# Interleaving the PE matmuls of two array halves in the RWKV chunk preparation and the chunk step, with explicit queue order

A Trainium2 kernel in Tile, reviewed for correctness before it was run.

## The reference

~~~python
import jax, jax.numpy as jnp
from jax import lax
import numpy as np
D_MODEL = 1024
BATCH = 1
SEQ = 1024
DEPTH = 1
RWKV_HEADS = 8
RWKV_HEAD_DIM = 64
RWKV_WIDTH = RWKV_HEADS * RWKV_HEAD_DIM
DECAY_LORA = 64
ICLR_LORA = 64
GATE_LORA = 160
RWKV_GN_EPS = 64e-5
L2_EPS = 1e-12
ATT_HEADS = 8
ATT_HEAD_DIM = 64
ATT_WIDTH = ATT_HEADS * ATT_HEAD_DIM
IDX_HEADS = 8
IDX_DIM = 64
TOPK_MAX = 256
Q_BLOCK = 128
ROPE_THETA = 10000.0
N_BRANCH = 2
BRANCH_WIDTH = RWKV_WIDTH
FFN_HIDDEN = 4 * D_MODEL
NORM_EPS = 1e-6
RWKV_IN_SIZES = (RWKV_WIDTH, RWKV_WIDTH, RWKV_WIDTH, DECAY_LORA, ICLR_LORA, GATE_LORA)
RWKV_IN = 3 * RWKV_WIDTH + DECAY_LORA + ICLR_LORA + GATE_LORA
DSA_IN_SIZES = (ATT_WIDTH, ATT_HEAD_DIM, ATT_HEAD_DIM, IDX_HEADS * IDX_DIM, IDX_DIM, IDX_HEADS)
DSA_IN = ATT_WIDTH + 2 * ATT_HEAD_DIM + IDX_HEADS * IDX_DIM + IDX_DIM + IDX_HEADS
GATE_IN = N_BRANCH * D_MODEL
N_IN = RWKV_IN + DSA_IN + GATE_IN
kernel_name = "hybrid_rwkv7_dsa_gated_block"
def split_cols(z, sizes):
    idx = np.cumsum(sizes)[:-1].tolist()
    return jnp.split(z, idx, axis=-1)
def rms_norm(x, g):
    xf = x.astype(jnp.float32)
    y = xf * lax.rsqrt(jnp.mean(xf * xf, axis=-1, keepdims=True) + NORM_EPS)
    return (y * g.astype(jnp.float32)).astype(x.dtype)
def rope_tables(T, d):
    inv = 1.0 / (ROPE_THETA ** (jnp.arange(0, d, 2, dtype=jnp.float32) / d))
    ang = jnp.arange(T, dtype=jnp.float32)[:, None] * inv[None, :]
    return jnp.cos(ang), jnp.sin(ang)
def apply_rope(x, cos, sin):
    d2 = x.shape[-1] // 2
    shape = (1, x.shape[1]) + (1,) * (x.ndim - 3) + (d2,)
    c = cos.reshape(shape)
    s = sin.reshape(shape)
    xf = x.astype(jnp.float32)
    x1, x2 = xf[..., :d2], xf[..., d2:]
    return jnp.concatenate([x1 * c - x2 * s, x2 * c + x1 * s], axis=-1).astype(x.dtype)
def token_shift(z, mu):
    prev = jnp.pad(z[:, :-1], ((0, 0), (1, 0), (0, 0)))
    return z + (prev - z) * mu
def rwkv7_mix(z, mu, decay_bias, w_decay_up, iclr_bias, w_iclr_up, w_gate_up,
              k_k, k_a, r_k, gn_w, gn_b):
    B, T, _ = z.shape
    H, N = RWKV_HEADS, RWKV_HEAD_DIM
    f32 = jnp.float32
    z = token_shift(z, mu)
    r, k, v, wd, ad, gd = split_cols(z, RWKV_IN_SIZES)
    w_log = -jax.nn.softplus(-(decay_bias + jnp.tanh(wd) @ w_decay_up)) - 0.5
    decay = jnp.exp(-jnp.exp(w_log.astype(f32)))
    iclr = jax.nn.sigmoid(iclr_bias + ad @ w_iclr_up)
    gate = jax.nn.sigmoid(gd) @ w_gate_up
    heads = lambda t: t.reshape(B, T, H, N).astype(f32)
    kk = heads(k * k_k)
    kk = kk / jnp.maximum(jnp.sqrt(jnp.sum(kk * kk, axis=-1, keepdims=True)), L2_EPS)
    k = k * (1.0 + (iclr - 1.0) * k_a)
    r_h, k_h, v_h, w_h, a_h = heads(r), heads(k), heads(v), heads(decay), heads(iclr)
    a_vec = -kk
    b_vec = kk * a_h
    def step(S, inp):
        r_t, w_t, k_t, v_t, a_t, b_t = inp
        sa = jnp.einsum('bhvk,bhk->bhv', S, a_t)
        S = (S * w_t[:, :, None, :] + sa[..., None] * b_t[:, :, None, :]
             + v_t[..., None] * k_t[:, :, None, :])
        return S, jnp.einsum('bhvk,bhk->bhv', S, r_t)
    tm = lambda t: jnp.moveaxis(t, 1, 0)
    S0 = jnp.zeros((B, H, N, N), f32)
    _, y = lax.scan(step, S0, (tm(r_h), tm(w_h), tm(k_h), tm(v_h), tm(a_vec), tm(b_vec)))
    y = jnp.moveaxis(y, 0, 1)
    mean = jnp.mean(y, axis=-1, keepdims=True)
    var = jnp.mean(jnp.square(y - mean), axis=-1, keepdims=True)
    y = ((y - mean) * lax.rsqrt(var + RWKV_GN_EPS) * gn_w.astype(f32).reshape(H, N)
         + gn_b.astype(f32).reshape(H, N))
    bonus = jnp.sum(r_h * k_h * r_k.astype(f32).reshape(H, N), axis=-1, keepdims=True) * v_h
    y = (y + bonus).reshape(B, T, RWKV_WIDTH)
    return (y * gate).astype(z.dtype)
def dsa_mix(z, cos, sin):
    B, T, _ = z.shape
    f32 = jnp.float32
    q, k, v, qi, ki, wi = split_cols(z, DSA_IN_SIZES)
    q = apply_rope(q.reshape(B, T, ATT_HEADS, ATT_HEAD_DIM), cos, sin)
    k = apply_rope(k, cos, sin)
    qi = apply_rope(qi.reshape(B, T, IDX_HEADS, IDX_DIM), cos, sin)
    ki = apply_rope(ki, cos, sin)
    wi = wi * (IDX_HEADS ** -0.5 * IDX_DIM ** -0.5)
    topk = min(TOPK_MAX, T // 4)
    nb = T // Q_BLOCK
    blocks = lambda t: jnp.moveaxis(t.reshape((B, nb, Q_BLOCK) + t.shape[2:]), 1, 0)
    key_pos = jnp.arange(T)
    gather = jax.vmap(lambda tab, i: tab[i])
    def one_block(args):
        q_b, qi_b, wi_b, qpos = args
        logits = jnp.einsum('bqhd,bsd->bqhs', qi_b, ki)
        score = jnp.einsum('bqh,bqhs->bqs', wi_b, jax.nn.relu(logits)).astype(f32)
        causal = key_pos[None, :] <= qpos[:, None]
        score = jnp.where(causal[None], score, -jnp.inf)
        _, idx = lax.top_k(score, topk)
        k_sel = gather(k, idx)
        v_sel = gather(v, idx)
        valid = idx <= qpos[None, :, None]
        s = jnp.einsum('bqhd,bqkd->bqhk', q_b, k_sel).astype(f32) * (ATT_HEAD_DIM ** -0.5)
        s = jnp.where(valid[:, :, None, :], s, -jnp.inf)
        p = jax.nn.softmax(s, axis=-1).astype(v_sel.dtype)
        return jnp.einsum('bqhk,bqkd->bqhd', p, v_sel)
    pos_blocks = jnp.arange(T).reshape(nb, Q_BLOCK)
    o = lax.map(one_block, (blocks(q), blocks(qi), blocks(wi), pos_blocks))
    return jnp.moveaxis(o, 0, 1).reshape(B, T, ATT_WIDTH)
def setup_inputs(seed: int = 0) -> dict:
    key = jax.random.key(seed)
    ks = jax.random.split(key, 20)
    f32 = jnp.float32
    L = DEPTH
    nrm = lambda k, shape, scale: jax.random.normal(k, shape, f32) * scale
    return {
        "x": nrm(ks[0], (BATCH, SEQ, D_MODEL), 1.0),
        "g_mix": 1.0 + nrm(ks[1], (L, D_MODEL), 0.02),
        "w_in": nrm(ks[2], (L, D_MODEL, N_IN), D_MODEL ** -0.5),
        "mu_shift": jax.random.uniform(ks[3], (L, RWKV_IN), f32),
        "decay_bias": jax.random.uniform(ks[4], (L, RWKV_WIDTH), f32, -6.0, 1.0),
        "w_decay_up": nrm(ks[5], (L, DECAY_LORA, RWKV_WIDTH), 0.5 * DECAY_LORA ** -0.5),
        "iclr_bias": nrm(ks[6], (L, RWKV_WIDTH), 0.5),
        "w_iclr_up": nrm(ks[7], (L, ICLR_LORA, RWKV_WIDTH), ICLR_LORA ** -0.5),
        "w_gate_up": nrm(ks[8], (L, GATE_LORA, RWKV_WIDTH), GATE_LORA ** -0.5),
        "k_k": 0.85 + nrm(ks[9], (L, RWKV_WIDTH), 0.02),
        "k_a": 1.0 + nrm(ks[10], (L, RWKV_WIDTH), 0.02),
        "r_k": nrm(ks[11], (L, RWKV_WIDTH), 0.1),
        "gn_w": 1.0 + nrm(ks[12], (L, RWKV_WIDTH), 0.02),
        "gn_b": nrm(ks[13], (L, RWKV_WIDTH), 0.01),
        "w_branch": nrm(ks[14], (L, N_BRANCH, BRANCH_WIDTH, D_MODEL), BRANCH_WIDTH ** -0.5),
        "w_out": nrm(ks[15], (L, D_MODEL, D_MODEL), D_MODEL ** -0.5),
        "g_ffn": 1.0 + nrm(ks[16], (L, D_MODEL), 0.02),
        "w_ffn_up": nrm(ks[17], (L, D_MODEL, FFN_HIDDEN), D_MODEL ** -0.5),
        "w_ffn_down": nrm(ks[18], (L, FFN_HIDDEN, D_MODEL), FFN_HIDDEN ** -0.5),
        "g_final": 1.0 + nrm(ks[19], (D_MODEL,), 0.02),
    }
def reference(x, g_mix, w_in, mu_shift, decay_bias, w_decay_up, iclr_bias, w_iclr_up,
              w_gate_up, k_k, k_a, r_k, gn_w, gn_b, w_branch, w_out, g_ffn,
              w_ffn_up, w_ffn_down, g_final):
    B, T, D = x.shape
    cos, sin = rope_tables(T, ATT_HEAD_DIM)
    for l in range(DEPTH):
        h = rms_norm(x, g_mix[l])
        z = h @ w_in[l]
        z_rwkv, z_dsa, z_gate = split_cols(z, (RWKV_IN, DSA_IN, GATE_IN))
        y_a = rwkv7_mix(z_rwkv, mu_shift[l], decay_bias[l], w_decay_up[l], iclr_bias[l],
                        w_iclr_up[l], w_gate_up[l], k_k[l], k_a[l], r_k[l], gn_w[l], gn_b[l])
        y_b = dsa_mix(z_dsa, cos, sin)
        branch = jnp.stack([y_a, y_b], axis=2)
        proj = jnp.einsum('btnc,ncd->btnd', branch, w_branch[l])
        gates = jax.nn.sigmoid(z_gate.reshape(B, T, N_BRANCH, D))
        merged = jnp.sum(gates * proj, axis=2)
        x = x + merged @ w_out[l]
        h2 = rms_norm(x, g_ffn[l])
        x = x + jnp.square(jax.nn.relu(h2 @ w_ffn_up[l])) @ w_ffn_down[l]
    return rms_norm(x, g_final)
_first_inputs = setup_inputs
def setup_inputs(seed=0):
    import zlib
    import numpy as np
    out = dict(_first_inputs(seed))
    spreads = {}
    factors = {'g_mix': 3.64,
     'w_decay_up': 7.239,
     'k_k': 64.0,
     'k_a': 7.765,
     'gn_w': 64.0,
     'gn_b': 64.0,
     'g_ffn': 20.227,
     'g_final': 8.092}
    for name, (base, spread) in spreads.items():
        noise = np.random.default_rng([zlib.crc32(name.encode()), seed]).standard_normal(out[name].shape)
        drawn = base * np.exp(spread * noise) if base else spread * noise
        out[name] = __import__('jax').numpy.asarray(drawn.astype(out[name].dtype))
    for name, factor in factors.items():
        out[name] = (out[name] * factor).astype(out[name].dtype)
    return out
_drawn_inputs = setup_inputs
def setup_inputs(seed=0):
    import zlib
    import numpy as np
    out = dict(_drawn_inputs(seed))
    spreads = {}
    factors = {'k_k': 200.0, 'gn_w': 10.57, 'gn_b': 19.749, 'g_final': 23.355, 'g_ffn': 2.836}
    for name, (base, spread) in spreads.items():
        noise = np.random.default_rng([zlib.crc32(name.encode()), seed]).standard_normal(out[name].shape)
        drawn = base * np.exp(spread * noise) if base else spread * noise
        out[name] = __import__('jax').numpy.asarray(drawn.astype(out[name].dtype))
    for name, factor in factors.items():
        out[name] = (out[name] * factor).astype(out[name].dtype)
    return out
~~~

## The kernel before

This version passed the check below.

Parts that the change does not touch are left out, as marked.

~~~python
from contextlib import ExitStack
import numpy as np
import concourse.bass as bass
import concourse.tile as tile
from concourse import mybir
from concourse._compat import with_exitstack
F32 = mybir.dt.float32
F32R = mybir.dt.float32r
I32 = mybir.dt.int32
I16 = mybir.dt.int16
BF16 = mybir.dt.bfloat16
AF = mybir.ActivationFunctionType
OP = mybir.AluOpType
AX = mybir.AxisListType
T = 1024
D = 1024
H = 8
N = 64
RW = 512
P = 128
C = 64
NCH = T // C
GC = 4
NG = NCH // GC
GT = GC * C
NB = T // P
TOPK = 256
FF = 4096
DEC = float(np.exp(-0.5))
NEG = -3.0e38
BIG = 1.0e30
PE_WINDOW = 32
FILL = [8, 2, 40, 3, 6, 22]
AHEAD = [6, 6, 6, 0, 0, 0, 0, 0, 1, 1, 0, 10]
FIN_LAG = 5
ATT_WINDOW = 12
N2 = 2
FIL3 = [2, 3, 4, 4, 3, 4, 2, 4, 5, 3, 3, 5]
SPL = [7]
FP = [0, 1, 2, 3]
XL = [[0, 1], [2, 3], [4, 5, 6, 7]]
OV = 0
GL = 2
QA = [1, 6]
QB = [2, 6]
QV = [1, 1]
LO = [0, 1, 2]
QF = 8
SCF = [0, 0, 1, 1, 0, 0, 0, 1]
RIN = [114, 5, 4, 4, 4, 4, 4, 4, 4]
SELECT = [([3, 4, 5], True), ([2, 6, 7], False)]
C_DSA = 1824
C_GATE = 3048
PR = dict(mu=0, dbias=14, ibias=18, kk=22, ka=26, rk=30, gnw=34, gnb=38, gmix=42, gffn=50, mu_tail=58)
NPR = 59
# ... lines 56 to 85 left out
def hybrid_block(ctx: ExitStack, tc: tile.TileContext, a, out, dbg=None, stop=99):
    nc = tc.nc
    dbg = dbg or {}
    PSUM = bass.MemoryType.PSUM
    const = ctx.enter_context(tc.tile_pool(name="const", bufs=1))
    base = ctx.enter_context(tc.tile_pool(name="base", bufs=1))
    dram = ctx.enter_context(tc.tile_pool(name="dram", bufs=1, space=bass.MemoryType.DRAM))
    ps_stack = ExitStack()
    psm_ = [ps_stack.enter_context(tc.tile_pool(name="psm", bufs=4, space=PSUM))]
    psd = ps_stack.enter_context(tc.tile_pool(name="psd", bufs=2, space=PSUM))
    psa_stack = ExitStack()
    psa = [psa_stack.enter_context(tc.tile_pool(name="psa", bufs=1, space=PSUM))]
    def acc():
        return psa[0].tile([P, 1024], F32, name="acc")
    def small():
        return psm_[0].tile([P, 512], F32, name="sm")
    def dense():
        return psd.tile([P, 512], F32, name="dn")
    x = a["x"][0]
    base.tile([P, 16], F32, name="pad", tag="pad0")
    h0_stack = ExitStack()
    hp = [h0_stack.enter_context(tc.tile_pool(name="hp0", bufs=1))]
    h1_stack = ExitStack()
    hp.append(h1_stack.enter_context(tc.tile_pool(name="hp1", bufs=1)))
    hT = [[hp[i].tile([P, 2, 512], F32R, name=f"hT{i}_{k}") for k in range(8)] for i in range(2)]
    xnp = ExitStack()
    xp = xnp.enter_context(tc.tile_pool(name="xnp", bufs=1))
    x_in = [xp.tile([P, D], F32, name=f"xt{t}") for t in range(NB)]
# ... lines 114 to 117 left out
    cst = const.tile([P, 4 * P + GT + 14], F32, name="cst")
    nc.sync.dma_start(cst, a["consts"])
    grow = base.tile([8, P], F32, name="grow", tag="ev", bufs=2)
    nc.sync.dma_start(grow, a["g_mix"][0].rearrange("(n p) -> n p", p=P))
    par = const.tile([P, 64], F32, name="par")
    x_load(XL[1])
    ident = cst[:, 0:128]
    gmask = cst[:, 128:256]
    hmask = cst[:, 256:384]
    cbias = cst[:, 384:512]
# ... lines 128 to 135 left out
    def rsqrt(v, n, tag, pool=base):
        y, b = [pool.tile([P, 8 if tag == "g" else 4], F32, name=nm, tag=nm + tag, bufs=2)[:, 0:n]
# ... lines 138 to 147 left out
        return y
    pe_hist, window = [], [ATT_WINDOW]
    def after(first, ins):
        tc.add_manual_dep(ins.ins, first.ins.name, mybir.DependencyInfo(
            mybir.DependencyClass.NoSync, mybir.DependencyReason.DATA), reason="order of a queue")
    def pe(ins):
        w = window[0]
        if len(pe_hist) >= w:
            after(pe_hist[-w], ins)
        pe_hist.append(ins)
        return ins
    def mm(*args, **kw):
        pe(nc.tensor.matmul(*args, **kw))
    def tr(*args):
        pe(nc.tensor.transpose(*args))
    def mm3y(ps, l, r, start, stop):
        mm(ps, l[0], r[0], start=start, stop=False)
        mm(ps, l[0], r[1], start=False, stop=False)
        mm(ps, l[1], r[0], start=False, stop=stop)
    def pull(gen, n):
        for _ in range(n):
            if next(gen, "end") == "end":
                return
    def split_tile(st, n, rows=P, eng=None, w=None):
        if w is None:
            w = base.tile([P, 2, 1024], F32R, name="w", tag="w", bufs=3)
# ... lines 174 to 178 left out
    def split_unit(src, dims, eng=None, room=None):
        st = base.tile([P, 1024], F32, name="st", tag="st", bufs=3)
# ... lines 181 to 189 left out
    def stream(units):
# ... lines 191 to 198 left out
        return rest()
    def mm3(ps, l, r, start, stop, shared=False):
        nc.tensor.matmul(ps, l[0], r[0], start=start, stop=False, skip_group_check=shared)
        nc.tensor.matmul(ps, l[0], r[1], start=False, stop=False, skip_group_check=shared)
        nc.tensor.matmul(ps, l[1], r[0], start=False, stop=stop, skip_group_check=shared)
    def ev4():
        return base.tile([P, 1024], F32, name="ev", tag="ev", bufs=2)
    def norm_transpose(get, hT, key, new, groups):
        for ts in groups:
# ... lines 208 to 210 left out
            ss = base.tile([P, 4], F32, name="ss4", tag="ss4", bufs=2)[:, 0:n]
# ... lines 212 to 219 left out
            for k in range(8):
                if k % per == 0:
                    ps = small()
                pv = ps[:, k % per * n * P:(k % per + 1) * n * P]
                for j in range(n):
                    nc.tensor.transpose(pv[:, j * P:(j + 1) * P], xs[j][:, k * P:(k + 1) * P], ident)
                g = pcol(key, k)
                hi = hT[half][k][:, 0, o:o + n * P]
# ... lines 228 to 231 left out
    def in_w(segs, eng=None):
        n = sum(w for _, w in segs)
        ws = []
        for kh in range(2):
            st = base.tile([P, 1024], F32, name="st", tag="st", bufs=3)
# ... lines 237 to 244 left out
    def in_a(weights, evac):
        n, ws = weights
        for half in range(2):
            z = ev4()
            for pr in range(2):
                ps = dense()
                for j in range(2):
                    t = 2 * pr + j
                    for k in range(8):
                        mm3(ps[:, j * 256:j * 256 + n], [hT[half][k][:, s_, t * P:(t + 1) * P] for s_ in range(2)],
                            [ws[k // 4][:, s_, k % 4, :] for s_ in range(2)],
                            start=(k == 0 and j == 0), stop=(k == 7), shared=True)
                nc.scalar.activation(z[:, pr * 512:(pr + 1) * 512].rearrange("p (t c) -> p t c", t=2)[:, :, 0:n],
                                     ps.rearrange("p (t c) -> p t c", t=2)[:, :, 0:n], AF.Copy)
            evac(half, z)
    kv_cols = [(C_DSA + 512, 128), (C_DSA + 1152, 72)]
    norm = norm_transpose(lambda t: x_in[t], hT, "gmix", lambda: xp.tile([P, D], F32, name="xn", tag="xn", bufs=4),
# ... lines 262 to 264 left out
    base.tile([P, 16], F32, name="pad", tag="pad1")
    x_load(XL[2])
    gp_ = small()
    nc.tensor.transpose(gp_[:, 0:8], grow, ident[0:8, 0:8])
    nc.vector.tensor_copy(par[:, PR["gmix"]:PR["gmix"] + 8], gp_[:, 0:8])
    pull(norm, 9)
    xnp.close()
    prow = base.tile([64, P], F32, name="prow", tag="st", bufs=3)
# ... lines 273 to 282 left out
    nc.sync.dma_start(prow[PR["mu_tail"]:PR["mu_tail"] + 1, 0:32], mu[1792:1824].rearrange("(n p) -> n p", n=1))
    pp = small()
    nc.tensor.transpose(pp[:, 0:64], prow, ident[0:64, 0:64])
    for c0, c1 in ((0, PR["gmix"]), (PR["gmix"] + 8, 64)):
        nc.vector.tensor_copy(par[:, c0:c1], pp[:, c0:c1])
    nkk = const.tile([P, 4], F32, name="nkk")
    nc.vector.tensor_scalar(nkk, par[:, PR["kk"]:PR["kk"] + 4], -1.0, None, op0=OP.mult)
    par1 = const.tile([P, 64], F32, name="par1")
    nc.vector.tensor_scalar(par1, par, -1.0, 1.0, op0=OP.mult, op1=OP.add)
    parh = const.tile([P, 8], F32, name="parh")
    nc.vector.tensor_scalar(parh, par[:, PR["dbias"]:PR["dbias"] + 8], 0.5, None, op0=OP.mult)
    dsa_stack = ExitStack()
    dsa = dsa_stack.enter_context(tc.tile_pool(name="dsa", bufs=1))
    def t4(name, dtype=F32):
        return dsa.tile([P, 1024], dtype, name=name, tag="t4", bufs=6)
    def t2(name, dtype=F32):
        return dsa.tile([P, RW], dtype, name=name, tag="t2", bufs=2)
    def big(name, dims, dtype=F32R):
        return dsa.tile([P] + dims, dtype, name=name, tag="big", bufs=2)
    q_dram = [dram.tile([T, RW], F32, name=f"qd{i}") for i in range(2)]
    kst0 = [dsa.tile([P, T], F32R, name=f"kst{s_}") for s_ in range(2)]
# ... lines 304 to 307 left out
    vs = dsa.tile([P, NB, 2 * N], F32R, name="vs")
    wis = dsa.tile([P, NB, H], F32, name="wis")
    def rope_apply(z, half, nh, room=None):
        if room is None:
            room = dsa.tile([P, 2, 1024], F32, name="rm", tag="room", bufs=2)
# ... lines 313 to 325 left out
    def evac_kv(half, z):
# ... lines 327 to 333 left out
        for g in range(2):
# ... lines 335 to 338 left out
            for s_ in range(2):
                ps = small()
                for t in range(4):
                    nc.tensor.transpose(ps[:, t * P:(t + 1) * P],
                                        hl[:, t, 2 * s_:2 * s_ + 2, :].bitcast(F32), ident)
                nc.scalar.activation(kst[g][s_][:, half * 512:(half + 1) * 512], ps, AF.Copy)
# ... lines 345 to 358 left out
    def q_stack(hl):
        qs = t4("qs", F32R)
        for g in range(2):
            ps = small()
            for j in range(4):
                nc.tensor.transpose(ps[:, j * P:(j + 1) * P],
                                    hl[:, 4 * g + j].rearrange("p s c -> p (s c)").bitcast(F32), ident)
            nc.scalar.activation(qs[:, g * 512:(g + 1) * 512], ps, AF.Copy)
        return qs.rearrange("p (h q) -> p h q", h=H)
    gz_dram = dram.tile([2, 8, P, T], F32, name="gzd")
    pj_dram = dram.tile([8, P, T], F32, name="pjd")
# ... lines 370 to 388 left out
    wq = in_w(cols[2])
    gate1 = gates(1, mm, stream(gate_units()))
    ahead = []
    def evac_last(half, z):
# ... lines 393 to 396 left out
    if "kst" in dbg:
        for g in range(2):
            for s_ in range(2):
                nc.sync.dma_start(dbg["kst"][g, s_], kst[g][s_].bitcast(F32))
    def scores(qs, h, g, n, new, mul=nc.tensor.matmul):
        ps = None
        for c0 in range(0, n, 512):
            c1 = min(n, c0 + 512)
            if c0 == 0 or new is small:
                ps, o = new(), c0
            for s_ in range(2):
                mul(ps[:, c0 - o:c1 - o], qs[:, h, :], kst[g][s_][:, c0:c1],
                    start=(s_ == 0), stop=(s_ == 1))
            if c1 == n or new is small:
                yield o, c1, ps[:, 0:c1 - o]
    sc = [dsa.tile([P, (b + 1) * P], F32, name=f"sc{b}") for b in range(NB)]
    nxt = None
    for b in range(NB):
        n = (b + 1) * P
        if (b + 1) * P > TOPK:
            qs = nxt if nxt else q_stack(ahead.pop(0))
            for h in range(H):
# ... lines 419 to 423 left out
                r = t4("rl")[:, 0:n]
                for c0, c1, ps in scores(qs, h, 1, n, small, mm):
                    nc.scalar.activation(r[:, c0:c1], ps, AF.Relu)
                if h == 0:
# ... lines 428 to 449 left out
    def key_room():
        t = dsa.tile([P, 2, 1024], F32R, name="room", tag="room", bufs=2)
        return t.rearrange("p s n -> p (s n)").bitcast(I16)
    def select(blocks, act=False):
# ... lines 454 to 456 left out
        def sm_(name, dtype=F32):
            return dsa.tile([P, m_], dtype, name=f"{name}{gi}")
        hi, lo = {}, {}
        room, o = None, 4096
        for b in reversed(blocks):
            n = (b + 1) * P
            if o + 2 * n > 4096:
                room, o = (key_room() if n > 384 else dsa.tile([P, 768], I16, name="room2")), 0
# ... lines 465 to 552 left out
    zd = dram.tile([4, P, 5, T], F32, name="zd")
    gt_dram = dram.tile([4, P, T], F32, name="gtd")
# ... lines 555 to 564 left out
    def shifted(c0, m, mkey, mi, fin):
        z = ev4()[0:m]
        last = base.tile([P, 1], F32, name="last", tag="last", bufs=2)[0:m]
# ... lines 568 to 583 left out
    def split_lr(z, n):
        w = dsa.tile([P, 2, 1024], F32R, name="lrt", tag="room", bufs=2)
# ... lines 586 to 588 left out
    def rwkv_in():
# ... lines 590 to 603 left out
        st = base.tile([P, 1024], F32, name="st", tag="st", bufs=3)
# ... lines 605 to 609 left out
        for which in range(2):
            for p in range(4):
                e = ev4()
                for hf in range(2):
                    ps = dense()
                    mm3y(ps, [up[:, s_, which * RW + p * P:which * RW + (p + 1) * P] for s_ in range(2)],
                         [lora[:, s_, hf * 512:(hf + 1) * 512] for s_ in range(2)], True, True)
                    nc.scalar.activation(e[:, hf * 512:(hf + 1) * 512], ps, AF.Tanh, bias=parh[:, 4 * which + p:4 * which + p + 1],
                                         scale=0.5)
# ... lines 619 to 626 left out
        st = base.tile([P, 1024], F32, name="st", tag="st", bufs=3)
# ... lines 628 to 631 left out
        for p in range(4):
            e = ev4()
            for hf in range(2):
                ps = dense()
                cs = slice(hf * 512, (hf + 1) * 512)
                mm3y(ps, [up[:, s_, p * P:(p + 1) * P] for s_ in range(2)], [g1[:, s_, cs] for s_ in range(2)],
                     True, False)
                mm3y(ps, [up[0:32, s_, RW + p * P:RW + (p + 1) * P] for s_ in range(2)],
                     [g2[0:32, s_, cs] for s_ in range(2)], False, True)
                nc.scalar.activation(e[:, cs], ps, AF.Copy)
                if hf:
# ... lines 643 to 645 left out
    yt_dram = dram.tile([2, 4, P, T], F32, name="ytd")
    A = {}
    def att_s(b, h):
        n = (b + 1) * P
        if h == 0:
            A[b] = dict(rs=dsa.tile([P, H], F32, name="rs", tag="rs", bufs=2),
                        mx=dsa.tile([P, H, 2], F32, name="mx", tag="mx", bufs=2))
# ... lines 653 to 662 left out
        A[b, h] = sm
        for _, _, ps in scores(A[b]["qs"], h, 0, n, acc, mm):
            nc.vector.tensor_tensor_reduce(sm, ps, sc[b], 1.0, NEG, op0=OP.add, op1=OP.max,
                                           accum_out=mx[:, h, 0:1])
# ... lines 667 to 671 left out
    def att_t(b, p):
        hi, lo = [big("pT", [NB, 2, P]) for _ in range(2)]
        A[b, "pT", p] = hi, lo
        for j0 in range(0, b + 1, 2):
            j1 = min(b + 1, j0 + 2)
            ps = small()
            pv = ps[:, 0:(j1 - j0) * 2 * P].rearrange("p (j e q) -> p j e q", e=2, q=P)
            for j in range(j0, j1):
# ... lines 680 to 683 left out
    def att_v(b, p):
# ... lines 685 to 687 left out
        yT = A[b]["yT"]
        ps = small()
        for j in range(b + 1):
            mm(ps[:, 0:2 * P], vs[:, j, :], hi[:, j].rearrange("p e q -> p (e q)"),
               start=(j == 0), stop=False, skip_group_check=True)
            mm(ps[0:64, 0:2 * P], vs[:, j, 0:N], lo[:, j].rearrange("p e q -> p (e q)"),
               start=False, stop=(j == b), skip_group_check=True)
        for e in range(2):
            r, q = slice(64 * e, 64 * e + 64), slice(e * P, (e + 1) * P)
            nc.scalar.activation(yT[r, p, :], ps[64:128, q], AF.Copy)
            nc.vector.tensor_tensor(yT[r, p, :], ps[0:64, q], yT[r, p, :], op=OP.add)
# ... lines 699 to 729 left out
    psa_c = ps_stack.enter_context(tc.tile_pool(name="psc", bufs=2, space=PSUM))
    def chps():
        return psa_c.tile([P, 512], F32, name="ch")
    rw_stack = ExitStack()
    rw = rw_stack.enter_context(tc.tile_pool(name="rw", bufs=1))
    def tmp(name, bufs):
        return rw.tile([P, GT], F32, name=name, tag=name, bufs=bufs)
    def c3(ap):
        return ap.rearrange("p (c t) -> p c t", c=GC)
    zb = rw.tile([P, C], BF16, name="zb")
    nc.gpsimd.memset(zb, 0.0)
    sbd = [rw.tile([P, 4, P], F32, name=f"sbd{i}") for i in range(2)]
    for i in range(2):
        nc.gpsimd.memset(sbd[i], 0.0)
    md = [dram.tile([2, GC, H, 32, 32], F32, name=f"md{g}") for g in range(NG)]
    mz = [dram.tile([3, 2, GC, H, 16, 16], F32, name=f"mz{g}") for g in range(NG)]
    mo = [dram.tile([2, GC, H, 16, 16], F32, name=f"mo{g}") for g in range(NG)]
    mp32 = [dram.tile([GC, H, 32, 32], F32, name=f"mq{g}") for g in range(NG)]
    bv_dram = dram.tile([4, P, T], F32, name="bvd")
    def prep(g, G):
        t0 = g * GT
        G["X"] = X = rw.tile([P, GC, 4, P], F32, name="X", tag="X", bufs=2)
        G["LT"] = LT = rw.tile([P, GC, H, 192], F32, name="LT", tag="LT", bufs=2)
        G["WV"] = WV = rw.tile([P, GC, H, N], F32, name="WV", tag="WV", bufs=2)
        G["pc"] = pc = rw.tile([P, GC, 4], F32, name="pc", tag="pc", bufs=2)
        G["sc"] = scl = rw.tile([P, GC, H], F32, name="scl", tag="scl", bufs=2)
        nc.gpsimd.memset(scl[64:128], 1.0)
        def elem(p):
            z = rw.tile([P, 4, GT], F32, name="zt", tag="zt", bufs=1)
            zv = rw.tile([P, GT], F32, name="zv", tag="zv", bufs=2)
# ... lines 760 to 762 left out
            L = tmp("L", 1)
            nc.vector.tensor_tensor_scan(L, rst, zs, 0.0, op0=OP.mult, op1=OP.add)
            Pt = rw.tile([P, GC, C + 1], F32, name="Pt", tag="Pt", bufs=2)
# ... lines 766 to 775 left out
            B = rw.tile([P, GC, P], F32, name="B", tag="B", bufs=2)
# ... lines 777 to 786 left out
        for p in range(4):
            zv, sq, rk, B = ahead
            if p < 3:
                ahead = elem(p + 1)
            ps = small()
            for c in range(GC):
                mm(ps[0:C, 2 * c:2 * c + 2], sq[:, c * C:(c + 1) * C], ind2, start=True, stop=True)
            sv = scl[0:C, :, 2 * p:2 * p + 2]
            nc.vector.tensor_scalar(sv, ps[0:C, 0:2 * GC].rearrange("p (c e) -> p c e", e=2), 1e-24, None, op0=OP.max)
            nc.vector.reciprocal(sv, sv)
            ps = small()
            for i in range(2):
                tr(ps[:, i * P:(i + 1) * P], zv[:, i * P:(i + 1) * P], ident)
            for c in range(GC):
                nc.scalar.activation(WV[64:128, c, 2 * p:2 * p + 2, :].rearrange("p h v -> p (h v)"),
                                     ps[64 * (c % 2):64 * (c % 2) + 64, (c // 2) * P:(c // 2 + 1) * P], AF.Copy)
            yield
            for e in range(2):
                r = slice(64 * e, 64 * e + 64)
                h = 2 * p + e
                ps = small()
                for c in range(GC):
                    mm(ps[:, c * P:(c + 1) * P], B[r, c, :], X[r, c, p, :], start=True, stop=True)
                for c in range(GC):
                    nc.vector.scalar_tensor_tensor(LT[:, c, h, 0:P], ps[:, c * P:(c + 1) * P], scl[:, c, h:h + 1],
                                                   gmask, op0=OP.mult, op1=OP.mult)
                yield
            ps = small()
            for c in range(GC):
                tr(ps[:, c * P:(c + 1) * P], B[:, c, :], ident)
            for c in range(GC):
                nc.vector.tensor_tensor(LT[:, c, 2 * p:2 * p + 2, P:P + C],
                                        ps[:, c * P:(c + 1) * P].rearrange("p (e n) -> p e n", e=2),
                                        scl[:, c, 2 * p:2 * p + 2].unsqueeze(2).to_broadcast([P, 2, C]), op=OP.mult)
            ps = small()
            mm(ps[:, 0:GT], hmask, rk, start=True, stop=True)
            bv = rw.tile([P, GT], F32, name="bv", tag="bv", bufs=1)
            nc.vector.tensor_tensor(bv, ps[:, 0:GT], zv, op=OP.mult)
            nc.sync.dma_start(bv_dram[p, :, t0:t0 + GT], bv)
            yield
    def invert(g, G):
        LT = G["LT"]
        for j in range(2):
            q = slice(32 * j, 32 * j + 32)
            nc.sync.dma_start(md[g][j].rearrange("c h s t -> s (c h) t"),
                              LT[q, :, :, q].rearrange("s c h t -> s (c h) t"))
        Z = rw.tile([P, 16, 16], F32, name="Z", tag="Z", bufs=1)
        for b in range(2):
            q = slice(16 * b, 16 * b + 16)
            nc.sync.dma_start(Z[64 * b:64 * b + 64], md[g][:, :, :, q, q].rearrange("j c h s t -> (j c h) s t"))
        A16 = rw.tile([P, 2 * GC, 16], F32, name="A16", tag="A16", bufs=1)
        for j in range(2):
            nc.sync.dma_start(mo[g][j].rearrange("c h s t -> s (c h) t"),
                              LT[32 * j:32 * j + 16, :, :, 32 * j + 16:32 * j + 32].rearrange("s c h t -> s (c h) t"))
        nc.sync.dma_start(A16, mo[g].rearrange("j c h s t -> (h s) (j c) t"))
        A32 = rw.tile([P, 2 * GC, 32], F32, name="A32", tag="m", bufs=1)
        nc.sync.dma_start(mp32[g].rearrange("c h s t -> s (c h) t"), LT[0:32, :, :, 32:64].rearrange("s c h t -> s (c h) t"))
        nc.sync.dma_start(A32, mp32[g].rearrange("c (e h) s t -> (h s) (c e) t", e=2))
        bd = rw.tile([P, 2 * GC, P], F32, name="bd", tag="bd", bufs=1)
# ... lines 846 to 850 left out
        def diag(h):
            return slice(32 * h, 32 * h + 32)
        def ce(ap):
            return ap.rearrange("p (c e) t -> p c e t", c=GC)
        spread(nc.gpsimd, bd, A16, ind8)
        Zt = rw.tile([P, 16, 16], F32, name="Zt", tag="Zt", bufs=1)
# ... lines 857 to 867 left out
        R16, P16 = [rw.tile([P, 2 * GC, 16], F32, name=nm, tag=nm, bufs=1) for nm in ("R16", "P16")]
        for dst, b in ((R16, 2), (P16, 1)):
            nc.sync.dma_start(dst, mz[g][b].rearrange("j c h s t -> (h s) (j c) t"))
        for j in range(2):
            for b in range(2):
                q = slice(32 * j + 16 * b, 32 * j + 16 * b + 16)
                nc.sync.dma_start(LT[q, :, :, q].rearrange("s c h t -> s (c h) t"),
                                  mz[g][b, j].rearrange("c h s t -> s (c h) t"))
        yield
        ps = small()
        for i in range(2 * GC):
            mm(ps[:, i * 16:(i + 1) * 16], bd[:, i, :], R16[:, i, :], start=True, stop=True)
        Q16 = rw.tile([P, 2 * GC, 16], F32, name="Q16", tag="A16", bufs=1)
        nc.scalar.activation(Q16.rearrange("p i t -> p (i t)"), ps[:, 0:2 * GC * 16], AF.Copy)
        bd2 = rw.tile([P, 2 * GC, P], F32, name="bd2", tag="zt", bufs=1)
# ... lines 883 to 885 left out
        for j in range(2):
            ps = small()
            for c in range(GC):
                mm(ps[0:16, c * P:(c + 1) * P], Q16[:, j * GC + c, :], bd2[:, j * GC + c, :], start=True, stop=True)
            nc.scalar.activation(LT[32 * j:32 * j + 16, :, :, 32 * j + 16:32 * j + 32],
                                 ps[0:16].rearrange("p (c h t) -> p c h t", c=GC, h=H), AF.Copy)
        R32, P32 = [rw.tile([P, 2 * GC, 32], F32, name=nm, tag=nm, bufs=1) for nm in ("R32", "P32")]
        for h in range(4):
            nc.scalar.activation(ce(P32[diag(h)]), LT[32:64, :, h:H:4, 32:64], AF.Copy)
        for h in range(4):
            nc.vector.transpose(ce(R32[diag(h)]), LT[0:32, :, h:H:4, 0:32])
        yield
        def four_heads(r):
            ps = small()
            for i in range(2 * GC):
                mm(ps[:, i * 32:(i + 1) * 32], bd[:, i, :], r[:, i, :], start=True, stop=True)
            return ps[:, 0:2 * GC * 32].rearrange("p (i t) -> p i t", t=32)
        pv = four_heads(R32)
# ... lines 904 to 907 left out
        for h in range(4):
            nc.scalar.activation(LT[0:32, :, h:H:4, 32:64], ce(pv[diag(h)]), AF.Copy)
        yield
    Ycur = [None]
    def chunk(g, G, c):
        ci = g * GC + c
        LT, WV, X = G["LT"][:, c], G["WV"][:, c], G["X"]
        cur, nxt = sbd[ci % 2], sbd[(ci + 1) % 2]
        St = rw.tile([P, 4, P], F32, name="St", tag="St")
        nc.gpsimd.tensor_tensor(St, cur, G["pc"][:, c, :].unsqueeze(2).to_broadcast([P, 4, P]), op=OP.mult)
        A = chps()
        mm(A[64:128, 0:2], zb, zb[:, 0:2], start=True, stop=False, skip_group_check=True)
        for h in range(H):
            mm(A[0:64, h * N:(h + 1) * N], LT[64:128, h, 0:C], WV[64:128, h, :],
               start=(h == 0), stop=False, skip_group_check=True)
        for p in range(4):
            mm(A[:, p * P:(p + 1) * P], X[:, c, p, :], cur[:, p, :], start=False, stop=False, skip_group_check=True)
        rhs = rw.tile([64, RW], F32, name="rhs", tag="rhs", bufs=1)
        nc.scalar.activation(rhs, A[0:64], AF.Copy)
        yield
        W = chps()
        for h in range(H):
            mm(W[0:64, h * N:(h + 1) * N], LT[0:64, h, 0:C], rhs[:, h * N:(h + 1) * N], start=True, stop=True)
        nc.scalar.activation(WV[0:64].rearrange("p h v -> p (h v)"), W[0:64], AF.Copy)
        yield
        Bp = chps()
        for h in range(H):
            mm(Bp[0:64, h * N:(h + 1) * N], LT[:, h, 2 * C:3 * C], WV[:, h, :], start=True, stop=True)
        Bv = Bp.rearrange("p (q e v) -> p q e v", q=4, e=2)
        for e in range(2):
            r = slice(64 * e, 64 * e + 64)
            for p in range(4):
                nc.vector.scalar_tensor_tensor(nxt[r, p, r], Bv[0:64, p, e, :], G["pc"][r, c, p:p + 1],
                                               St[r, p, r], op0=OP.mult, op1=OP.add)
        for h in range(H):
            mm(A[64:128, h * N:(h + 1) * N], LT[:, h, C:2 * C], WV[:, h, :], start=False, stop=True,
               skip_group_check=True)
        if ci % 2 == 0:
            Ycur[0] = rw.tile([P, RW], F32, name="Y", tag="Y", bufs=2)
        nc.scalar.activation(Ycur[0][64 * (ci % 2):64 * (ci % 2) + 64], A[64:128], AF.Copy)
        yield
    def finish(tt, Yt):
        if "Y" in dbg:
# ... lines 951 to 953 left out
        for src in (bv_dram, gt_dram):
            o.append(rw.tile([P, RW], F32, name="fo", tag="fo", bufs=2))
            nc.sync.dma_start(o[-1].rearrange("p (c t) -> p c t", c=4),
                              src[:, :, tt * P:(tt + 1) * P].rearrange("c p t -> p c t"))
        for p in range(4):
            cs = slice(p * P, (p + 1) * P)
            nc.vector.scalar_tensor_tensor(o[0][:, cs], o[0][:, cs], pcol("gnb", p), o[1][:, cs],
                                           op0=OP.add, op1=OP.mult)
            nc.scalar.activation(o[1][:, cs], o[1][:, cs], AF.Copy, scale=pcol("gnw", p))
        Y3 = Yt.rearrange("p (h v) -> p h v", h=H)
        mean = rw.tile([P, H], F32, name="mean", tag="mean", bufs=2)
# ... lines 965 to 967 left out
        sq = rw.tile([P, RW], F32, name="ysq", tag="fin", bufs=1)
        nc.scalar.activation(sq, Yt, AF.Square)
        var = rw.tile([P, H], F32, name="var", tag="var", bufs=2)
# ... lines 971 to 974 left out
        yield
        ps = small()
        for p in range(4):
            tr(ps[:, p * P:(p + 1) * P], Yt[:, p * P:(p + 1) * P], ident)
# ... lines 979 to 990 left out
    def fill():
        yield from gates(0, mm, ws)
        for hf in range(2):
            yT = branch_in(1, hf, [hp[0].tile([P, 2, 512], F32R, name="yTb", tag=f"hT0_{4 * hf + c}") for c in range(4)])
# ... lines 995 to 1000 left out
    def branch_in(br, hf, tiles, n=512):
        for c in range(4):
            st = base.tile([P, 1024], F32, name="st", tag="st", bufs=3)[:, 0:n]
# ... lines 1004 to 1022 left out
    def gate_load(g, q, d, hf):
        cs = slice(hf * 512, (hf + 1) * 512)
        nc.sync.dma_start(g, gz_dram[:, d, :, cs].rearrange("b p t -> p b t"))
        ld = nc.sync.dma_start(q, pj_dram[d, :, cs])
# ... lines 1027 to 1034 left out
    x1_dram = dram.tile([T, D], F32, name="x1d")
    yT1, gates1 = [], []
    def fill2():
        yT = branch_in(0, 0, [hp[0].tile([P, 2, 512], F32R, name="yTa", tag=f"hT0_{c}") for c in range(4)])
        mg, gates_, room = [], [], None
        def gates_in(d):
            g = hp[0].tile([P, 2, 512], F32, name="ga", tag=f"hT0_{6 + d % 2}")
# ... lines 1042 to 1045 left out
        for d, ps in branch(yT):
            if len(gates_) <= d + 1 < 8 and ps is None:
                gates_in(d + 1)
            if ps is not None:
                if d == 0:
                    room = rw.tile([P, 6, 2, 512], F32R, name="LT", tag="LT", bufs=2)
                mg.append(room[:, d] if d < 6 else hp[0].tile([P, 2, 512], F32R, name="mg", tag=f"hT0_{d - 2}"))
                gate_merge(mg[d], *gates_[d], ps)
            yield
        yT1.extend(hp[0].tile([P, 2, 512], F32R, name="yT1", tag=f"hT0_{c}") for c in range(4))
        for c in range(4):
            if c == 1:
                branch_in(0, 1, yT1, 256)
            if c == GL:
                g0 = hp[0].tile([P, 2, 512], F32, name="ga", tag="hT0_6")
                q01 = hp[0].tile([P, 2, 512], F32, name="ga", tag="hT0_7")
                gates1.extend([(g0, q01[:, 0]), (None, q01[:, 1])])
                gate_load(g0, q01[:, 0], 0, 1)
            cs = slice(c * 256, (c + 1) * 256)
            wk = []
            pss = {}
            order = [(pr, j, k) for pr in range(2) for j in range(2) for k in range(8)]
            order.sort(key=lambda z: z[2] // 4 + (c == 0 and z[2] == 7))
            for n_, (pr, j, k) in enumerate(order):
                if k // 4 == len(wk):
                    wk.append(next(ws))
                if pr not in pss:
                    xs = base.tile([P, 1024], F32, name="st", tag="st", bufs=3)[:, 0:512] \
                        .rearrange("p (t c) -> p t c", t=2)
                    rows = slice(2 * pr * P, (2 * pr + 2) * P)
                    nc.sync.dma_start(xs, x[rows, cs].rearrange("(t p) c -> p t c", p=P))
                    pss[pr] = dense(), xs, rows
                ps, xs, rows = pss[pr]
                t = 2 * pr + j
                for i, (a_, b_) in enumerate(((0, 0), (0, 1), (1, 0))):
                    mm(ps[:, j * 256:(j + 1) * 256], mg[k][:, a_, t * P:(t + 1) * P],
                       wk[k // 4][:, b_, k % 4, :], start=(j == 0 and k == 0 and i == 0),
                       stop=(k == 7 and i == 2), skip_group_check=True)
                if j == 1 and k == 7:
                    e = ev4()[:, 0:512].rearrange("p (t c) -> p t c", t=2)
# ... lines 1086 to 1142 left out
    NF = FF // P // 2
    mp_stack = ExitStack()
    mp = mp_stack.enter_context(tc.tile_pool(name="mp", bufs=1))
    pst_stack, psf_stack = ExitStack(), ExitStack()
    psm_[0] = pst_stack.enter_context(tc.tile_pool(name="pst", bufs=2, space=PSUM))
    psa[0] = psf_stack.enter_context(tc.tile_pool(name="psf", bufs=3, space=PSUM))
    def g8(name):
        return mp.tile([P, 4, 512], F32, name=name, tag="g8", bufs=4)
    def g8b(name):
        return mp.tile([P, 4, 512], F32, name=name, tag="g8b", bufs=2)
    def k2(name):
        return mp.tile([P, 512], F32, name=name, tag="k2", bufs=3)
# ... lines 1155 to 1157 left out
    x1 = [mp.tile([P, 1024], F32, name="x1", tag="x4", bufs=10) for _ in range(8)]
    merged = [mp.tile([P, 2, 512], F32R, name="mg", tag="mh", bufs=8) for _ in range(8)]
# ... lines 1160 to 1173 left out
    def normed(half):
# ... lines 1175 to 1179 left out
        ss = base.tile([P, 4], F32, name="ss4", tag="ss4", bufs=2)
# ... lines 1181 to 1187 left out
    def channels(xs, k, up=False):
        ps = psu.tile([P, 512], F32, name="up") if up else small()
        for j in range(4):
            (tr if second else nc.tensor.transpose)(ps[:, j * P:(j + 1) * P], xs[j][:, k * P:(k + 1) * P], ident)
        return ps, pcol("gffn", k)
    R = {}
    raw0, second = [], None
    def norm_first():
# ... lines 1196 to 1198 left out
        for p in (2, 4):
            R[p] = [hp[0].tile([P, 2, 512], F32R, name="h2", tag=f"hT0_{4 * (p == 4) + k}") for k in range(4)]
# ... lines 1201 to 1209 left out
    ON_VECTOR = [(1, 1), (1, 3), (5, 1), (5, 3), (7, 1), (7, 3), (3, 1), (6, 1)]
    def norm_second(xs):
        def h2(k, n):
            if n < 8:
                return mp.tile([P, 2, 512], F32R, name="h2", tag="mh", bufs=8)
            if n < 18:
                return mp.tile([P, 2, 512], F32R, name="h2", tag="x4", bufs=10)
            return base.tile([P, 2, 512], F32R, name="h2", tag="ev", bufs=2)
        c1, b22 = [], []
        for _ in range(2):
            t_ = base.tile([P, 2, 512], F32, name="c1", tag="ev", bufs=2)
            c1 += [t_[:, 0], t_[:, 1]]
            t_ = mp.tile([P, 2, 512], F32, name="b22", tag="x4", bufs=10)
            b22 += [t_[:, 0], t_[:, 1]]
        N_OF = {1: 0, 5: 4, 7: 8, 3: 12, 6: 16}
        for p in (1, 5):
            R[p] = [h2(k, N_OF[p] + k) for k in range(4)]
        STT = nc.vector.scalar_tensor_tensor
# ... lines 1228 to 1247 left out
    for c in range(4):
# ... lines 1249 to 1251 left out
        for kh in range(2):
            w = next(ws)
            if c < 2 and kh == 0:
                for t in (range(0, 4) if c else range(4, 8)):
                    after(unit_load[0] if c else ld, nc.sync.dma_start(x1[t], (x if t > 3 else x1_dram)[t * P:(t + 1) * P, :]))
            for t, k in sorted([(t, k) for t in range(4) for k in range(4)], key=lambda z: c + kh == 1 and z[1] == 3):
                ps, kk = ac[:, t * 256:(t + 1) * 256], kh * 4 + k
                mm3(ps, [merged[kk][:, s_, t * P:(t + 1) * P] for s_ in range(2)],
                    [w[:, s_, k, :] for s_ in range(2)],
                    start=(kk == 0 and t % 2 == 0), stop=(kk == 7), shared=True)
                if kk == 7 and t % 2:
                    for u in (t - 1, t):
# ... lines 1264 to 1273 left out
    psu = psu_stack.enter_context(tc.tile_pool(name="psu", bufs=6, space=PSUM))
    w_up = a["w_ffn_up"][0]
    LEFT = {1: (0, "+", 3), 2: (2, "+", 3), 3: (0,), 4: (3,), 5: (0, "+", 1), 6: (2, "-", 0), 7: (1, "-", 3)}
    SLOT = {3: 0, 6: 1, 7: 2, 4: 3, 1: 4, 2: 5, 5: 6}
    hc_dram = dram.tile([NF, 7, P, 512], F32, name="hcd")
    def up_raw(f):
        st = base.tile([P, 1024], F32, name="st", tag="st", bufs=3)
# ... lines 1281 to 1283 left out
    def up_operands(blocks, prods):
        w = base.tile([P, 2, 1024], F32R, name="w", tag="w", bufs=3)
# ... lines 1286 to 1296 left out
    CB = {}
# ... lines 1298 to 1300 left out
    def up_product(f, p, l):
        ps = psu.tile([P, 512], F32, name="up")
# ... lines 1303 to 1308 left out
        TT = nc.vector.tensor_tensor
# ... lines 1310 to 1339 left out
    PRE = 3
# ... lines 1341 to 1371 left out
    RIGHT = {1: (0, "+", 3), 2: (0,), 3: (1, "-", 3), 4: (2, "-", 0), 5: (3,), 6: (0, "+", 1), 7: (2, "+", 3)}
    RESULT = {1: ((0, 1), (3, 1)), 2: ((2, 1), (3, -1)), 3: ((1, 1), (3, 1)), 4: ((0, 1), (2, 1)),
              5: ((0, -1), (1, 1)), 6: ((3, 1),), 7: ((0, 1),)}
    ORDER = [(5, (3,)), (7, (2,)), (4, (0,)), (2, ()), (1, ()), (3, (1,)), (6, ())]
    wblocks = {}
    def wb_room(b, f):
        k = f // 2
        if b == 3:
            return hp[0].tile([P, 2, 512], F32, name="wb3", tag=f"hT0_{k}")
        if b == 0:
            return mp.tile([P, 2, 512], F32, name="wb0", tag="x4", bufs=10)
        return mp.tile([P, 2, 512], F32, name=f"wb{b}", tag="mh", bufs=8)
    queue = []
    def in_order(ins):
        if queue:
            after(queue[-1], ins)
# ... lines 1388 to 1393 left out
    def down_operands(p, loads, f):
        for b in loads:
            down_load(b, f)
        st = base.tile([P, 1024], F32, name="st", tag="st", bufs=3)
        in_order(nc.sync.dma_start(st[:, 0:512], hc_dram[f, SLOT[p]]))
        w = base.tile([P, 2, 1024], F32R, name="w", tag="w", bufs=3)
# ... lines 1400 to 1410 left out
    LAG = 2
# ... lines 1412 to 1419 left out
    def square(t, i):
        cs = slice(i * 512, (i + 1) * 512)
        if t not in ssq:
# ... lines 1423 to 1425 left out
            ssq[t] = mp.tile([P, 4], F32, name="ss", tag=f"ssf{t}"), rooms[t]
# ... lines 1427 to 1450 left out
    for i, (p, loads, f) in enumerate(todo):
        if f == 0:
            n_ = ORDER.index((p, loads))
            pss = [small() if n_ % 3 == 1 and tt > 1 else psu.tile([P, 512], F32, name="up") for tt in range(4)]
# ... lines 1455 to 1492 left out
_INS = ["x", "g_mix", "w_in", "mu_shift", "decay_bias", "w_decay_up", "iclr_bias", "w_iclr_up", "w_gate_up",
        "k_k", "k_a", "r_k", "gn_w", "gn_b", "w_branch", "w_out", "g_ffn", "w_ffn_up", "w_ffn_down", "g_final"]
def kernel(**inputs):
# ... lines 1496 to 1500 left out
    for name, arr in [(n, np.ascontiguousarray(inputs[n])) for n in _INS] + [("consts", consts), ("rope", rope)]:
        arrays[f"in_{name}"] = arr
        aps[name] = nc.dram_tensor(f"in_{name}", arr.shape, mybir.dt.from_np(arr.dtype), kind="ExternalInput").ap()
    out = nc.dram_tensor("out_0", (1, T, D), F32, kind="ExternalOutput").ap()
# ... lines 1505 to 1509 left out
~~~

## The change

The change places matmuls that use different parts of the PE array next to each other so that they can overlap. In `prep`, the two heads of a pair contract over partitions 0-63 and 64-127; they now alternate chunk by chunk into two PSUM tiles. In `chunk`, the state product into `Bp[0:64]` and the output product into `A[64:128]` alternate head by head. A new helper, `in_turn`, adds an ordering edge to the preceding PE instruction, so that the scheduler keeps the alternation.

~~~diff
--- before.py
+++ after.py
@@ -157,8 +157,13 @@
         pe_hist.append(ins)
         return ins
     def mm(*args, **kw):
         pe(nc.tensor.matmul(*args, **kw))
+    def in_turn(follows, *args, **kw):
+        ins = nc.tensor.matmul(*args, **kw)
+        if follows:
+            after(pe_hist[-1], ins)
+        pe(ins)
     def tr(*args):
         pe(nc.tensor.transpose(*args))
     def mm3y(ps, l, r, start, stop):
         mm(ps, l[0], r[0], start=start, stop=False)
@@ -800,17 +805,18 @@
             for c in range(GC):
                 nc.scalar.activation(WV[64:128, c, 2 * p:2 * p + 2, :].rearrange("p h v -> p (h v)"),
                                      ps[64 * (c % 2):64 * (c % 2) + 64, (c // 2) * P:(c // 2 + 1) * P], AF.Copy)
             yield
+            pair = [small(), small()]
+            for c in range(GC):
+                for e in range(2):
+                    r = slice(64 * e, 64 * e + 64)
+                    in_turn(c + e, pair[e][:, c * P:(c + 1) * P], B[r, c, :], X[r, c, p, :], start=True, stop=True)
             for e in range(2):
-                r = slice(64 * e, 64 * e + 64)
                 h = 2 * p + e
-                ps = small()
                 for c in range(GC):
-                    mm(ps[:, c * P:(c + 1) * P], B[r, c, :], X[r, c, p, :], start=True, stop=True)
-                for c in range(GC):
-                    nc.vector.scalar_tensor_tensor(LT[:, c, h, 0:P], ps[:, c * P:(c + 1) * P], scl[:, c, h:h + 1],
-                                                   gmask, op0=OP.mult, op1=OP.mult)
+                    nc.vector.scalar_tensor_tensor(LT[:, c, h, 0:P], pair[e][:, c * P:(c + 1) * P],
+                                                   scl[:, c, h:h + 1], gmask, op0=OP.mult, op1=OP.mult)
                 yield
             ps = small()
             for c in range(GC):
                 tr(ps[:, c * P:(c + 1) * P], B[:, c, :], ident)
@@ -931,18 +937,17 @@
         nc.scalar.activation(WV[0:64].rearrange("p h v -> p (h v)"), W[0:64], AF.Copy)
         yield
         Bp = chps()
         for h in range(H):
-            mm(Bp[0:64, h * N:(h + 1) * N], LT[:, h, 2 * C:3 * C], WV[:, h, :], start=True, stop=True)
+            in_turn(h, Bp[0:64, h * N:(h + 1) * N], LT[:, h, 2 * C:3 * C], WV[:, h, :], start=True, stop=True)
+            in_turn(1, A[64:128, h * N:(h + 1) * N], LT[:, h, C:2 * C], WV[:, h, :], start=False, stop=True,
+                    skip_group_check=True)
         Bv = Bp.rearrange("p (q e v) -> p q e v", q=4, e=2)
         for e in range(2):
             r = slice(64 * e, 64 * e + 64)
             for p in range(4):
                 nc.vector.scalar_tensor_tensor(nxt[r, p, r], Bv[0:64, p, e, :], G["pc"][r, c, p:p + 1],
                                                St[r, p, r], op0=OP.mult, op1=OP.add)
-        for h in range(H):
-            mm(A[64:128, h * N:(h + 1) * N], LT[:, h, C:2 * C], WV[:, h, :], start=False, stop=True,
-               skip_group_check=True)
         if ci % 2 == 0:
             Ycur[0] = rw.tile([P, RW], F32, name="Y", tag="Y", bufs=2)
         nc.scalar.activation(Ycur[0][64 * (ci % 2):64 * (ci % 2) + 64], A[64:128], AF.Copy)
         yield
~~~

## The check

The check is the build for the chip, then a run in the instruction-level simulator with its race detector on. The run must end, and the outputs must be finite and agree with the reference within bounds. The ways it can end:

A. it passes
B. a data race: two accesses to the same memory (SBUF, PSUM or DRAM) that nothing orders, a PSUM bank conflict among them
C. a semaphore race: a wait that different increments can meet, or an increment or clear that is not ordered with a wait and can change what the wait sees
D. deadlock or hang: instructions wait on each other for ever, whether the build finds the cycle, the simulator stops, or the run times out
E. NaN or inf turns up in an output or on the way
F. wrong values: finite, but they differ from the reference by more than the check allows
G. a read of memory that was never written or still holds another tile's data, or an access out of bounds
H. the build refuses the kernel: no space, an operand or instruction that the hardware rules do not allow, or a check of the builder such as low-precision accumulation
I. the chip stops the program with an error

## The review, before the run

**PSUM banks in `chunk`.** This is the first risk, because `Bp` uses `start=True` while the accumulation in `A` is still open.
- Each `chps()` tile is [128, 512] fp32, which is one whole bank, and the pool has two slots.
- `A` stays live until the `Ycur` evacuation. `W` has the second slot and is released after the copy into `WV[0:64]`. `Bp` can therefore only take `W`'s bank.
- The Trainium skill's PSUM page says that a starting matmul clears written-bits only in its own bank and the quadrants it writes. Eight `start=True` writes to `Bp[0:64]` leave the bits of `A` alone.
- In `A[64:128]`, the `zb` matmul cleared the bits and the `X` matmuls overwrote and set all 512 columns. The `start=False` products still add exactly once per column block, so the sums are unchanged.

**Data order in `chunk`.**
- Both products read `LT` and `WV`, and `WV[0:64]` is written before the yield that precedes them.
- The `A` matmuls move ahead of the `nxt` updates. Those updates read `Bp`, `pc` and `St` and write `nxt`. None of these is touched by the `A` matmuls, so the swap breaks no dependency.
- VectorE may read `Bp` while PE finishes head 7 of `A`; those are different banks. ScalarE reads `A[64:128]` after all eight writes, through tracked dependencies.
- The column tiles are 0-63 and 64-127, with outputs on disjoint partitions.

**PSUM banks in `prep`.**
- `pair = [small(), small()]` gives two tiles that are live together, hence two banks. Row tile 0 writes only `pair[0]` and row tile 64 writes only `pair[1]`, so different row tiles never meet in one bank.
- Every matmul is `start=True, stop=True` on its own 128 columns. A later start clears bits but not data, exactly as before.
- The reads use `pair[e][:, c * P:(c + 1) * P]` with `h = 2 * p + e`, which matches the row slice `r` used for that `e`.

**Slots of `psm`.** This place deserves the least trust.
- Previously one slot was held at a time. Now two are taken together, and `pair[1]` is held across the first yield of the `e` loop.
- The pool has four slots. The visible code that can run between these yields is `chunk` (only `chps`), `finish` (one `small`) and `fill`, where the tiles shown are `dense`.
- `invert` evacuates its `small` tiles locally in the visible code. Two for the pair plus one for `finish` is three of four. An overlapping `invert` would make four, and it would still drain.
- The readers of `pair` need only `scl`, `gmask` and an `LT` slot. That slot is freed by older chunk work, which needs no `small`.
- The bodies of `gates` and `branch` are partly hidden. A deadlock would need them to hold two or more `small` tiles across yields.

**Ordering edges.**
- `in_turn` reads `pe_hist[-1]` before `pe(ins)` appends, so it names the previous instruction and not itself.
- Every edge, the window edge `pe_hist[-w]` included, runs forward in code order, so the edges alone form no cycle.
- `pair[0]` is first written before `pair[1]`, which agrees with the allocation order.
- The edge is NoSync, but both ends are on PE. It joins matmuls of different tiles, so it replaces no needed cross-engine wait.
- `follows` is zero only for the first matmul of each run (`c + e` and `h`). `pe_hist` is long since filled by then.

**Other points checked.**
- The number of yields in `prep` is still two for the `e` loop, so the fill schedule does not shift.
- Shapes, dtypes, start partitions and the operands of each matmul are those of the old code. `skip_group_check` stays on `A`.
- No new SBUF or PSUM pool is opened. There are no new unwritten reads: all 512 columns of each `pair` tile and of `A[64:128]` are written before they are read.
- Numerics: each output element is the same sum, in the same order.

Chances: A 92%, B 1.5%, C 0.5%, D 3%, E 0.5%, F 1%, G 0.5%, H 0.7%, I 0.3%.
Forecast: A

## The result

The version passed the check. It also gave the right result on a Trainium2 chip.

## Which parts matter

Each of these was run through the same check:

- the change without its part at lines 804 to 812 (from `for e in range(2):`) of the kernel before: passed the check
- the change without its part at lines 935 to 935 (from `mm(Bp[0:64, h * N:(h + 1) * N], LT[:, h, 2 * C:3 * C], WV[:, h, :], st`) of the kernel before: gave wrong values ("output 0 (1, 1024, 1024): relative error 1.146e+00 (under 2e-2 is asked for); farthest at (0, 631, 543): 534.0335083007812 for -568.11181640625")
- the change without its part at lines 942 to 944 (from `for h in range(H):`) of the kernel before: gave wrong values ("output 0 (1, 1024, 1024): relative error 2.013e-01 (under 2e-2 is asked for); farthest at (0, 642, 131): 181.08897399902344 for 502.5687255859375")

## Why

**The state and output products in `chunk`.** The riskiest point is that `Bp` opens with `start=True` while `A` is still accumulating. Two things keep them apart.
- A `chps()` tile is [128, 512] fp32, one full bank, and `psc` has two slots. `A` is live until `nc.scalar.activation(Ycur[0]..., A[64:128], AF.Copy)`, so `Bp` can only follow `W` into the other bank.
- `Bp` writes partitions 0-63 and the output product writes `A[64:128]`. By the Trainium skill's PSUM page, a start clears written-bits only in its own bank and in the quadrants it writes. The bits of `A` survive eight starts in `Bp`.

In `A[64:128]`, `mm(A[64:128, 0:2], zb, ...)` clears the bits and leaves zeros in two columns. The `X` matmuls add to those zeros and overwrite the other columns. Each interleaved product, `start=False`, then adds once to its own 64 columns.

**Exactly once.** Two runs with a part left out decide this. With the interleaved lines reverted to the old `mm(Bp[0:64], ...)`, the trailing loop is still deleted and nothing computes the output product into `A`. That run gave relative error 1.146e+00. With only the deletion undone, the trailing loop adds the product a second time, because it too is `start=False`. That run gave 2.013e-01. Both errors are finite and raised no other complaint, so only the comparison caught them. The insertion and the deletion must go together.

**Moving the product ahead of the state update.** The `scalar_tensor_tensor` updates write `nxt`. The moved matmuls read `LT` and `WV` and write `A`. They share no written bytes, so no dependency was reversed. `WV[0:64]` is written before the preceding `yield`.

**The pair in `prep`.** `pair = [small(), small()]` gives each row half its own bank, and `pair[e][:, c * P:(c + 1) * P]` is read back with `h = 2 * p + e`. Choosing the tile by chunk instead of by `e` would put products of two row halves side by side in one bank. The PSUM page calls such overlapping writes a collision (not run). Reading `pair[1 - e]` would give each head the other's product (not run).

The change without this part also passed. The `chunk` interleaving therefore does not depend on it.

**Order edges.** `in_turn` takes `pe_hist[-1]` before `pe(ins)` appends the new instruction, so it names the sibling and not itself. Neither loop contains a `yield`, so no other generator can put an entry between siblings in `pe_hist`. The edges fix the order of the siblings; they do not bar the scheduler from placing other ready PE work between them. All added edges run forward in code order on PE. Appending first would have made an instruction depend on itself (not run).

**PSUM slots.** `psm` has `bufs=4`, and the pair now holds two slots at once, the second across a `yield`. The build and the run ended, so the slots suffice for this schedule.

**Not settled.** No run shows how many slots were in use at the peak, nor what happens with fewer than four. No run tested the change with the edges of `in_turn` removed, so none shows whether they matter to correctness. By the code they only fix the order of PE work. No timing is shown either, so the gain from overlap is open.

## On a chip

The version also gave the right result on a Trainium2 chip, so its values were right in that run. By the Trainium skill's PSUM page, overlapping row-tile writes to one bank and quadrant collide on the chip; the code avoids this with one bank per row half in `pair`. Whether the interleaved matmuls really overlap in time rests on nothing shown.

## The review in hindsight

The forecast was right. The deciding step was the bank and quadrant count in `chunk`: `A` holds one `psc` slot, `Bp` takes the bank of `W`, and the output products "still add exactly once per column block". The two failing partial runs confirm that this once-only count carries the result.

One sentence was loose. "the `X` matmuls overwrote and set all 512 columns" skips columns 0:2, whose bits the `zb` matmul had already set. There the `X` matmuls add to zero, because `zb` is all zeros. The outcome is the same, but the zero seed is what makes it so.

The `psm` slots were named as the place of least trust and were closed only in part by visible code. The passing run settled that for this schedule.

## What to carry to other kernels

When accumulating matmuls are moved into another loop, count that each product is issued exactly once: a `start=False` product that is dropped or repeated can give finite wrong numbers and no error, as in both failing partial runs here. When matmuls of different row or column groups are interleaved, list the bank and quadrants of every output and confirm that no start falls on an accumulation still open there. Give each row group its own bank, and recount the pool's slots when tiles that were held one at a time become live together.
